# A change to a kernel

A Trainium2 kernel in raw Bass. Each change is traced through the code before it is run; then its result is given, and at the end why.

## The inputs

From the reference program:

~~~python
D_MODEL = 1024
BATCH = 1
SEQ = 512
DEPTH = 2
CHUNK = 64
N_META = 16
BLOCK_Q = 128
EPS = 1e-6
SB_HEADS = 8
SB_HEAD_DIM = D_MODEL // 16
SB_WIDTH = SB_HEADS * SB_HEAD_DIM
CONV_CH = D_MODEL // 2
CONV_K = 3
IN_COLS = 3 * SB_WIDTH + 3 * CONV_CH
POOL_WINDOWS = (2, 4, 8, 16)
POOL_CH = D_MODEL // len(POOL_WINDOWS)
PEER_HEADS = 8
PEER_NKEYS = 128
PEER_N = PEER_NKEYS * PEER_NKEYS
PEER_TOPK = 16
PEER_HALF = 128
PEER_TOKEN_BLOCK = 128
N_EVEN = (DEPTH + 1) // 2
N_ODD = DEPTH // 2
kernel_name = 'hybrid_stickbreak_conv_pool_peer_encoder'
_drawn_inputs = setup_inputs
def setup_inputs(seed: int = 0) -> dict:
    key = jax.random.key(seed)
    ks = jax.random.split(key, 16)
    f32 = jnp.float32
    nrm = lambda k, shape, scale: jax.random.normal(k, shape, f32) * scale
    gain = lambda k, shape: 1.0 + 0.02 * jax.random.normal(k, shape, f32)
    return {
        'x': nrm(ks[0], (BATCH, SEQ, D_MODEL), 1.0),
        'meta_tokens': nrm(ks[1], (N_META, D_MODEL), 1.0),
        'even_norm_g': gain(ks[2], (N_EVEN, D_MODEL)),
        'even_w_in': nrm(ks[3], (N_EVEN, D_MODEL, IN_COLS), D_MODEL ** -0.5),
        'even_q_norm_g': gain(ks[4], (N_EVEN, SB_HEAD_DIM)),
        'even_k_norm_g': gain(ks[5], (N_EVEN, SB_HEAD_DIM)),
        'even_conv_w': nrm(ks[6], (N_EVEN, CONV_K, CONV_CH), CONV_K ** -0.5),
        'even_w_out': nrm(ks[7], (N_EVEN, SB_WIDTH + CONV_CH, D_MODEL), (SB_WIDTH + CONV_CH) ** -0.5),
        'odd_norm_g': gain(ks[8], (N_ODD, D_MODEL)),
        'odd_pool_w': nrm(ks[9], (N_ODD, len(POOL_WINDOWS), POOL_CH, POOL_CH), POOL_CH ** -0.5),
        'odd_pool_scale': gain(ks[10], (N_ODD, D_MODEL)),
        'ffn_norm_g': gain(ks[11], (DEPTH, D_MODEL)),
        'peer_w_query': nrm(ks[12], (DEPTH, D_MODEL, PEER_HEADS * 2 * PEER_HALF), D_MODEL ** -0.5),
        'peer_sub_keys': nrm(ks[13], (DEPTH, 2, PEER_HEADS, PEER_NKEYS, PEER_HALF), PEER_HALF ** -0.5),
        'peer_u': nrm(ks[14], (DEPTH, PEER_N, D_MODEL), D_MODEL ** -0.5),
        'peer_v': nrm(ks[15], (DEPTH, PEER_N, D_MODEL), PEER_HEADS ** -0.5),
    }
def setup_inputs(seed=0):
    import zlib
    import numpy as np
    out = dict(_drawn_inputs(seed))
    spreads = {}
    factors = {'even_q_norm_g': 4.287,
     'even_k_norm_g': 3.897,
     'odd_norm_g': 10.816,
     'odd_pool_scale': 10.066,
     'ffn_norm_g': 2.998}
    for name, (base, spread) in spreads.items():
        noise = np.random.default_rng([zlib.crc32(name.encode()), seed]).standard_normal(out[name].shape)
        drawn = base * np.exp(spread * noise) if base else spread * noise
        out[name] = __import__('jax').numpy.asarray(drawn.astype(out[name].dtype))
    for name, factor in factors.items():
        out[name] = (out[name] * factor).astype(out[name].dtype)
    return out
~~~

## The kernel

This version passes the check below. Parts that the changes do not touch are left out, as marked.

~~~python
import itertools
import numpy as np
import concourse.bass as bass
from concourse import mybir
from contextlib import ExitStack
F32 = mybir.dt.float32
BF16 = mybir.dt.bfloat16
U32 = mybir.dt.uint32
ALU = mybir.AluOpType
ACT = mybir.ActivationFunctionType
AX = mybir.AxisListType
P = 128
# ... lines 13 to 18 left out
HEADS = 8
# ... lines 20 to 24 left out
TOPK = 16
EXPERTS = NKEYS * NKEYS
CHUNK = 16
# ... lines 28 to 67 left out
        before = [n for n in range(self.row) if ORDER[n] == self.group]
# ... lines 69 to 80 left out
def program(nc, x, x_T, x_cat, meta_tokens, mixer_small, even_w_in, even_w_out, odd_norm_g, odd_pool_w, odd_pool_scale, ffn_norm_g, peer_w_query,
# ... lines 82 to 84 left out
    with ctx:
# ... lines 86 to 96 left out
        psum = ctx.enter_context(nc.psum_tensor("psum", [P, 8, 512], F32))
# ... lines 98 to 153 left out
        sv = sb("sv", [P, LISTS, TOPK])
        si = sb("si", [P, LISTS, TOPK], U32)
        sif = sb("sif", [P, LISTS, TOPK])
        tv = sb("tv", [P, 2, TOPK])
        tpos = sb("tpos", [P, 2, TOPK], U32)
        ta = sb("ta", [P, 2, TOPK], U32)
        tb = sb("tb", [P, 2, TOPK], U32)
        ia = sb("ia", [P, 2, TOPK])
        ib = sb("ib", [P, 2, TOPK])
        iota16 = sb("iota16", [P, TOPK])
        top_s = sb("top_s", [P, P])
        top_i = sb("top_i", [P, P])
        soft = sb("soft", [P, P])
# ... lines 167 to 198 left out
        QUERY_BANK, LATE_BANK = psum[:, 4, :], psum[:, 5, :]
# ... lines 200 to 278 left out
        s_gate = sem("gates_ready")
        s_midx = sem("meta_indices_selected")
        s_gateT = sem("meta_gates_selected")
        s_mgate = sem("meta_gates_copied")
# ... lines 283 to 298 left out
        s_meta_rows = sem("meta_rows_repeated")
# ... lines 300 to 323 left out
        def score_banks(pair, heads, bank, n):
            first = score_bank(pair, heads[0], bank)
            return psum[:, first:first + len(heads), 0:n]
# ... lines 327 to 459 left out
        def expert_constants(pool):
            nc.gpsimd.iota(iota16[:, :], pattern=[[1, TOPK]], base=0, channel_multiplier=0,
# ... lines 462 to 751 left out
        def late_bank(i):
            return psum[:, 3, :] if i in (4, 6) else LATE_BANK
        BANK_FREE = {4: 2, 5: 2, 6: 3, 7: 4, 8: 6, 9: 7}
        def project_tensor(pe, i):
            t, half = PROJECTED[i // 2], i % 2
            c = slice(512 * half, 512 * half + 512)
            dst = psum[0:rows_of(t), i, :] if i < 4 else late_bank(i)
            if i >= 4:
                pe.wait_ge(s_mix, BANK_FREE[i])
                pe.wait_ge(s_read, 1)
                wait(pe, s_q, 1 if i == 5 else 0)
                pe.wait_ge(s_x[t], 16)
                nc.tensor.matmul(dst, ident[:, :], hres[:, t, c], start=True, stop=False)
            for k in range(KD):
                last = nc.tensor.matmul(dst, catT[:, k, cols_of(t)], w_out_sb[:, k, c], start=(i < 4 and k == 0), stop=(k == KD - 1))
            last.then_inc(s_proj, 1)
# ... lines 768 to 785 left out
        def take_projected(act, i):
            act.wait_ge(s_proj, i - 1)
            t, half = PROJECTED[i // 2], i % 2
            nc.scalar.copy(hres[:, t, 512 * half:512 * half + 512], late_bank(i)).then_inc(s_mix, 1)
        def mixer_scalar(act):
# ... lines 791 to 864 left out
            def meta_residual():
# ... lines 866 to 869 left out
                norm_scalar(act, 0, META, META_ROWS)
# ... lines 871 to 903 left out
        def mixer_vector(dve):
# ... lines 905 to 980 left out
            def softplus(pair, heads, segment):
# ... lines 982 to 987 left out
                def keep_causal(v, first, rows=P):
                    n = v.shape[-1]
                    mask = causal[0:rows, first:first + n].unsqueeze(1).to_broadcast([rows, len(heads), n])
# ... lines 991 to 1053 left out
            for pair in range(1, HEAD_PAIRS):
# ... lines 1055 to 1059 left out
                if pair < HEAD_PAIRS - 1:
                    copy_qk_last(pair + 1)
                    if pair == 1:
                        norm_vector(dve, 0, META, META_ROWS, 0)
# ... lines 1064 to 1066 left out
        def norm_scalar(act, job, n, src):
            wait(act, s_hb, job)
            if not (isinstance(job, int) and job < 2):
                act.wait_ge(s_qT_ps, first_piece(job) - 1)
            apart(act)
            nc.scalar.activation(squares[0:n, :], src, ACT.Square, accum_out=ss[0:n, 0:1]).then_inc(s_hsq, 1)
            act.wait_ge(s_hsq, 2 * job + 1)
            nc.scalar.activation(rstd[0:n, 0:1], ss[0:n, 0:1], ACT.Ln, scale=1.0 / D, bias=eps_col[0:n, :]).then_inc(s_hsq, 1)
            act.wait_ge(s_hsq, 2 * job + 2)
            nc.scalar.activation(rstd[0:n, 0:1], rstd[0:n, 0:1], ACT.Exp, scale=-0.5).then_inc(s_hguess, 1)
# ... lines 1077 to 1085 left out
        def norm_vector(dve, job, n, src, layer):
            dve.wait_ge(s_hguess, job + 1)
            newton(dve, Steps(dve, s_hnewton, (NEWTON + 1) * job), rstd[0:n, 0:1], ss[0:n, 0:1], D, rstd[0:n, 0:1], s_hnewton)
            dve.wait_ge(s_hnewton, (NEWTON + 1) * (job + 1))
            dve.wait_ge(s_ffng, 16 * (layer + 1))
            hb_free(dve, job)
            nc.vector.scalar_tensor_tensor(out=hb_of(job)[0:n, :], in0=src, scalar=rstd[0:n, 0:1], in1=ffn_g[0:n, :],
                                           op0=ALU.mult, op1=ALU.mult).then_inc(s_hb, 1)
            dve.wait_ge(s_hb, job + 1)
# ... lines 1095 to 1120 left out
                for g in range(BLOCKS):
                    nc.tensor.matmul(rows_for((f + 1) % 2)[BLOCK * g:BLOCK * g + BLOCK, c],
                                     ident[:, BLOCK * b:BLOCK * b + BLOCK], hb_of(job)[:, c],
                                     start=True, stop=True).then_inc(s_fill, 1)
        def start_tensor(pe, job, n, layer):
            pe.wait_ge(s_hb, job + 1)
            if isinstance(job, int) and job == 0:
                for k in range(KD):
                    last = nc.tensor.transpose(FB[:, n * k:n * k + n], hb_of(job)[0:n, P * k:P * k + P], ident[0:n, 0:n])
                last.then_inc(s_hbT_ps, 1)
                return
            pe.wait_ge(s_keys, 16 * (layer + 1))
            pe.wait_ge(s_wq, 16 * (KD - WQ_EARLY + KD * layer))
            if isinstance(job, int) and job == 2:
                pe.wait_ge(s_read, first_piece(2))
            elif not isinstance(job, int) or job > 2:
                pe.wait_ge(s_routed, first_piece(job) + 1)
            wait(pe, s_hbT, 2 * job)
            wait(pe, s_qT, first_piece(job))
            for k in range(KD):
                last = nc.tensor.transpose((FA, FB)[k // 4][:, n * (k % 4):n * (k % 4) + n], hb_of(job)[0:n, P * k:P * k + P],
                                           ident[0:n, 0:n])
            last.then_inc(s_hbT_ps, 1)
        def query_tensor(pe, piece, s, n, k0, k1, dst):
            for k in range(k0, k1):
                ins = nc.tensor.matmul(dst[0:n, :], hbT[:, k, 0:n], wq[:, k, bass.ts(s, 512)],
                                       start=(k == 0), stop=(k == KD - 1))
            if k1 == KD:
                ins.then_inc(s_q_ps, 1)
        def query_scalar(act, piece, n, src):
            act.wait_ge(s_q_ps, piece + 1)
            nc.scalar.copy(q_sb[0:n, :], src[0:n, :]).then_inc(s_q, 1)
        def queryT_tensor(pe, piece, n):
            pe.wait_ge(s_q, piece)
            apart(pe)
            for i in range(LISTS):
                last = nc.tensor.transpose(FB[:, n * i:n * i + n], q_sb[0:n, P * i:P * i + P], ident[0:n, 0:n])
            last.then_inc(s_qT_ps, 1)
        def queryT_scalar(act, piece, n):
            act.wait_ge(s_qT_ps, piece)
            nc.scalar.copy(q_T[:, :, 0:n], FB[:, 0:LISTS * n].rearrange("p (a n) -> p a n", a=LISTS)).then_inc(s_qT, 1)
        GROUPS = HEADS // 2
        def meta_queries_tensor(pe, k0, k1):
            pe.wait_ge(s_hbT, 2)
            if k0 == 0:
                pe.wait_ge(s_wq_first, 16 * WQ_EARLY)
            else:
                pe.wait_ge(s_wq, 16 * (KD - WQ_EARLY))
            for k in range(k0, k1):
                for g in range(GROUPS):
                    last = nc.tensor.matmul(FB[32 * g:32 * g + 32, :], hbT[:, k, 0:32], wq[:, k, 512 * g:512 * g + 512],
                                            start=(k == 0), stop=(k == KD - 1))
                    if k == KD - 1:
                        last.then_inc(s_meta_q_ps, 1)
        def meta_turned_tensor(pe):
            pe.wait_ge(s_meta_q, 1)
            for i in range(LISTS):
                last = nc.tensor.transpose(FB[:, P * i:P * i + P], q_sb[:, P * i:P * i + P], ident[:, :])
            last.then_inc(s_q_ps, 1)
        def meta_scores_tensor(pe):
            pe.wait_ge(s_qT, 1)
            pe.wait_ge(s_keys, 16)
            for i in range(LISTS):
                for g in range(GROUPS):
                    last = nc.tensor.matmul(FB[32 * g:32 * g + 32, P * i:P * i + P], q_T[:, i, 32 * g:32 * g + 32],
                                            keysT[:, LISTS * g + i, :], start=True, stop=True)
                    if i == LISTS - 1 and g < GROUPS - 1:
                        last.then_inc(s_spread, 1)
            last.then_inc(s_sc, 1)
        def meta_query_scalar(act):
            act.wait_ge(s_meta_q_ps, GROUPS)
            nc.scalar.copy(q_sb[:, :], FB).then_inc(s_meta_q, 1)
# ... lines 1193 to 1199 stand in the diff
            last.then_inc(done, 1)
        def meta_indices_vector(dve):
            dve.wait_ge(s_midx, 1)
            nc.vector.tensor_scalar(idxT[:, cols(0)], META_IDX, 0.0, None, ALU.add).then_inc(s_idx, 1)
        def meta_gates_vector(dve):
            dve.wait_ge(s_gateT, 1)
            nc.vector.tensor_copy(gateT[:, cols(0)], META_GATE).then_inc(s_mgate, 1)
        def meta_rows_tensor(pe):
            pe.wait_ge(s_setup, SETUP_STEPS)
            pe.wait_ge(s_hd, 1)
            for half in range(2):
                last = nc.tensor.matmul(meta_rows[:, half, :], spread[:, :], meta_hf[:, 512 * half:512 * half + 512],
                                        start=True, stop=True)
            last.then_inc(s_meta_rows, 1)
        def scores_tensor(pe, piece, s, n):
            pe.wait_ge(s_qT, piece + 1)
            for i in range(LISTS):
                lists = keysT[:, bass.ds(LISTS * s + i, 1), :].rearrange("p a k -> p (a k)")
                last = nc.tensor.matmul(FA[0:n, P * i:P * i + P], q_T[:, i, 0:n], lists, start=True, stop=True)
            last.then_inc(s_sc, 1)
        s_read = sem("key_scores_read")
        s_meta_q_ps = sem("meta_queries_multiplied")
        s_meta_q = sem("meta_queries_copied")
        s_spread = sem("meta_scores_ready")
        s_routed_in = sem("key_numbers_as_floats")
        s_onehot = sem("onehot_step")
        def topk_stages(dve, piece, s, n, meta=False):
            c = Steps(dve, s_topk, TOPK_STEPS * piece)
            e = Steps(dve, s_onehot, 8 * piece)
            r = slice(0, n)
            lists = [(FB if meta else FA)[r, P * i:P * i + P] for i in range(LISTS)]
            works = [work[r, P * i:P * i + P] for i in range(LISTS)]
            cands = [cand[r, 256 * h:256 * h + 256] for h in range(2)]
            cworks = [work[r, 256 * h:256 * h + 256] for h in range(2)]
            cand4 = cand[r, :].rearrange("p (h a b) -> p h a b", h=2, a=TOPK)
            work4 = work[r, :].rearrange("p (h a b) -> p h a b", h=2, a=TOPK)
            def best8(vals, src):
                c.settle()
                apart(dve)
                for i in range(len(src)):
                    c.did(nc.vector.max(vals[r, i, 0:8], src[i]))
            def numbers8(vals, idx, src, dst, done=None):
                c.settle()
                apart(dve)
                for i in range(len(src)):
                    c.did(nc.vector.max_index(idx[r, i, 0:8], vals[r, i, 0:8], src[i]))
                for i in range(len(src)):
                    ins = nc.vector.match_replace(dst[i], vals[r, i, 0:8], src[i], -3e38)
                    if done is not None and i == len(src) - 1:
                        ins.then_inc(done, 1)
                    else:
                        c.did(ins)
            def next8(vals, dst):
                c.settle()
                apart(dve)
                for i in range(len(dst)):
                    c.did(nc.vector.max(vals[r, i, 8:16], dst[i]))
            def next_numbers8(vals, idx, dst):
                c.settle()
                apart(dve)
                for i in range(len(dst)):
                    c.did(nc.vector.max_index(idx[r, i, 8:16], vals[r, i, 8:16], dst[i]))
            def lists_best():
                if meta:
                    dve.wait_ge(s_spread, GROUPS - 1)
                dve.wait_ge(s_sc, piece + 1)
                apart(dve)
                for i in range(LISTS):
                    c.did(nc.vector.max(sv[r, i, 0:8], lists[i]))
            def lists_numbers():
                numbers8(sv, si, lists, works, s_read)
                dve.wait_ge(s_read, piece + 1)
            def sums():
                c.settle()
                v = sv[r, :, :].rearrange("p (h a) k -> p h a k", a=2)
                for h in range(2):
                    c.did(nc.vector.tensor_tensor(cand4[:, h], v[:, h, 0, :].unsqueeze(2).to_broadcast([n, TOPK, TOPK]),
                                                  v[:, h, 1, :].unsqueeze(1).to_broadcast([n, TOPK, TOPK]), ALU.add))
                nc.vector.tensor_copy(sif[r, :, :], si[r, :, :]).then_inc(s_routed_in, 1)
            def split_places():
                c.settle()
                nc.vector.tensor_copy(top_s[r, bass.ts(s, 2 * TOPK)], tv[r, :, :].rearrange("p a b -> p (a b)"))
                c.did(nc.vector.tensor_scalar(ta[r, :, :], tpos[r, :, :], 4, None, ALU.logical_shift_right))
                c.did(nc.vector.tensor_scalar(tb[r, :, :], tpos[r, :, :], TOPK - 1, None, ALU.bitwise_and))
                c.settle()
                for src, hot in ((ta, cand4), (tb, work4)):
                    for h in range(2):
                        e.did(nc.vector.tensor_tensor(hot[:, h], src[r, h, :].unsqueeze(2).to_broadcast([n, TOPK, TOPK]),
                                                      iota16[r, :].unsqueeze(1).to_broadcast([n, TOPK, TOPK]), ALU.is_equal))
            def look_up():
                e.settle()
                dve.wait_ge(s_routed_in, piece + 1)
                for a_, hot in ((0, cand4), (1, work4)):
                    for h in range(2):
                        e.did(nc.vector.tensor_tensor(hot[:, h], hot[:, h],
                                                      sif[r, 2 * h + a_, :].unsqueeze(1).to_broadcast([n, TOPK, TOPK]), ALU.mult))
# ... lines 1296 to 1299 left out
            def number():
                c.settle()
                nc.vector.scalar_tensor_tensor(out=top_i[r, bass.ts(s, 2 * TOPK)], in0=ia[r, :, :].rearrange("p a b -> p (a b)"),
# ... lines 1303 to 1309 left out
        TOPK_STAGES = 13
        def counted(job):
            return 1 if isinstance(job, int) and job == 0 else job
        def piece_indices(dve, s):
            c = slice(2 * TOPK * s, 2 * TOPK * s + 2 * TOPK)
            nc.vector.tensor_scalar(idxT[:, c], top_i[:, c], 0.0, None, ALU.add).then_inc(s_piece, 1)
            t3 = top_s[:, c].rearrange("p (h k) -> p h k", k=TOPK)
            s3 = soft[:, c].rearrange("p (h k) -> p h k", k=TOPK)
            if s == 0:
                dve.wait_ge(s_gateT, 1)
            nc.vector.tensor_tensor(s3, t3, t3[:, :, 0:1].to_broadcast([P, 2, TOPK]), ALU.subtract).then_inc(s_plog, 1)
        def piece_exponentials(act, s):
            act.wait_ge(s_plog, s + 1)
            c = slice(2 * TOPK * s, 2 * TOPK * s + 2 * TOPK)
            nc.scalar.activation(soft[:, c], soft[:, c], ACT.Exp).then_inc(s_pexp, 1)
        def piece_gates(dve, s):
            h = slice(2 * s, 2 * s + 2)
            c = slice(2 * TOPK * s, 2 * TOPK * s + 2 * TOPK)
            s3 = soft[:, c].rearrange("p (h k) -> p h k", k=TOPK)
            dve.wait_ge(s_pexp, s + 1)
            t = Steps(dve, s_pstep, 3 * s)
            t.did(nc.vector.tensor_reduce(soft_sum[:, h], s3, AX.X, ALU.add))
            t.settle()
            t.did(nc.vector.reciprocal(soft_r[:, h], soft_sum[:, h]))
            t.settle()
            t.did(nc.vector.tensor_tensor(gateT[:, c].rearrange("p (h k) -> p h k", k=TOPK), s3,
                                          soft_r[:, h].unsqueeze(2).to_broadcast([P, 2, TOPK]), ALU.mult))
            t.settle()
        def logits_vector(dve, job, n, heads=HEADS):
            r = slice(0, n)
            dve.wait_ge(s_routed, first_piece(job + 1) + 1)
            t3 = top_s[r, 0:TOPK * heads].rearrange("p (h k) -> p h k", k=TOPK)
            s3 = soft[r, 0:TOPK * heads].rearrange("p (h k) -> p h k", k=TOPK)
            nc.vector.tensor_tensor(s3, t3, t3[:, :, 0:1].to_broadcast([n, heads, TOPK]), ALU.subtract).then_inc(s_exp_in, 1)
        def gates_vector(dve, job, n, heads=HEADS):
            r = slice(0, n)
            s3 = soft[r, 0:TOPK * heads].rearrange("p (h k) -> p h k", k=TOPK)
            dve.wait_ge(s_exp, counted(job))
            c = Steps(dve, s_tail, GATE_STEPS * (counted(job) - 1))
            c.did(nc.vector.tensor_reduce(soft_sum[r, 0:heads], s3, AX.X, ALU.add))
            c.settle()
            c.did(nc.vector.reciprocal(soft_r[r, 0:heads], soft_sum[r, 0:heads]))
            c.settle()
            nc.vector.tensor_tensor(s3, s3, soft_r[r, 0:heads].unsqueeze(2).to_broadcast([n, heads, TOPK]), ALU.mult).then_inc(s_gate, 1)
        def cols(u):
            return slice(2 * P, 2 * P + META) if isinstance(u, int) and u == 0 else bass.ds(CHUNK * ((u + 15) % 16), CHUNK)
        def tables_vector(dve, job, n, layer):
            dve.wait_ge(s_gate, counted(job))
# ... lines 1358 to 1361 left out
            nc.vector.tensor_copy(gateT[:, bass.ds(col, n)], soft[:, 0:n]).then_inc(s_gtab, 1)
            nc.vector.tensor_scalar(idxT[:, bass.ds(col, n)], top_i[:, 0:n], float(EXPERTS * layer), None,
                                    ALU.add).then_inc(s_idx, 1)
        def tail_scalar(act, job, n, heads=HEADS):
            act.wait_ge(s_exp_in, counted(job))
            nc.scalar.activation(soft[0:n, 0:TOPK * heads], soft[0:n, 0:TOPK * heads], ACT.Exp).then_inc(s_exp, 1)
# ... lines 1368 to 1464 left out
        def batch_rows(m):
            j, c, rows = BATCHES[m]
            first = CHUNK * number(j, c)
            return first + rows[0], first + rows[-1] + 1
# ... lines 1469 to 1527 left out
        def open_block(pe, j, b):
# ... lines 1529 to 1532 left out
            for n in range(PARTS):
                nc.tensor.matmul(block_part(b, n), ident[:, block_rows(b)], tile_of(j % XT)[:, part_cols(n)],
# ... lines 1535 to 1554 left out
        def staged_cells(u, table, staging):
            c = (u - 1) % TILE_CHUNKS
            col = P * ((u - 1) // TILE_CHUNKS % 2) + 2 * TOPK * (c // 2)
# ... lines 1558 to 1570 left out
        def stage_gates(act, u, par):
            j, c = (u - 1) // TILE_CHUNKS, (u - 1) % TILE_CHUNKS
            if j == 0:
                act.wait_ge(s_pstep, 3 * (c // 2 + 1))
            else:
                act.wait_ge(s_gtab, j)
            if u > 2:
                act.wait_ge(s_gmul, QUADS * (u - 1))
            for cell, entry in staged_cells(u, gateT, gate_u[par]):
                nc.scalar.copy(cell, entry).then_inc(s_gate_u, 1)
        s_gmul = sem("gated_dots_ready")
        def columns_scalar(act, j, c, hooks=()):
            u = number(j, c)
            par = 0 if j is None else (1 + c) % 2
            for i in range(CHUNK):
                b, rows = batch(j, c, i)
                m, n = QUADS * u + b, len(rows)
                if i == rows[0]:
                    act.wait_ge(s_garg, m + 1)
                    wait(act, s_weight, m)
                    if m < EARLY_BATCHES:
                        nc.scalar.activation(ge[:, 0:n], ga[:, 0:n], ACT.Exp, scale=-GELU_B).then_inc(s_gexp, 1)
                    else:
                        nc.scalar.activation(ge[:, 0:n], ga[:, 0:n], ACT.Exp, scale=-GELU_B).then_inc(s_gact, 1)
                        act.wait_ge(s_gact, 2 * (m - EARLY_BATCHES) + 1)
                        nc.scalar.activation(ge[:, 0:n], ge[:, 0:n], ACT.Ln, bias=1.0).then_inc(s_gact, 1)
                        act.wait_ge(s_gact, 2 * (m - EARLY_BATCHES) + 2)
                        nc.scalar.activation(ge[:, 0:n], ge[:, 0:n], ACT.Exp, scale=-1.0).then_inc(s_gexp, 1)
                    act.wait_ge(s_weight, m + 1)
                wait(act, s_acc, PARTS * (CHUNK * u + i + 1 - W_SLOTS))
                base = fold if j is None else block_fold
                nc.scalar.activation(w_col[:, i % W_SLOTS, 0:base.shape[-1]], base[:, :], ACT.Copy,
                                     scale=weight[par][:, i:i + 1]).then_inc(s_wcol, 1)
                at_token(hooks, i)
# ... lines 1605 to 1650 left out
        def gelu_weights(pool, m):
# ... lines 1652 to 1657 left out
            else:
                pool.wait_ge(s_mgate, 1)
# ... lines 1660 to 1668 left out
        def dots_vector(dve, j, c, hooks=()):
            u = number(j, c)
            par = 0 if j is None else (1 + c) % 2
            for i in range(CHUNK):
                at = Place(j, i if j is None else CHUNK * c + i)
                b, rows_now = batch(j, c, i)
                m = QUADS * u + b
                if i == 0 and u > 1:
                    dve.wait_ge(s_gmul, QUADS * (u - 1))
                dve.wait_ge(s_ring[at.group], 16 * (at.uses + 1))
                if j is None:
                    rows = meta_rows.rearrange("p a b -> p (a b)")
                else:
                    f = (TILE_ROWS * j + CHUNK * c + i) // RUN
                    rows = rows_for((f + 1) % 2)
                    if i % RUN == 0:
                        dve.wait_ge(s_fill, FILL_STEPS * (f + 1))
                cell = u_cell(at)
                nc.vector.scalar_tensor_tensor(out=cell, in0=cell, scalar=1.0, in1=rows,
                                               op0=ALU.mult, op1=ALU.mult, accum_out=dot[par][:, i:i + 1]).then_inc(s_dot, 1)
                if i == rows_now[0] and 1 <= m <= EARLY_BATCHES:
                    if i > 0:
                        early_weights(dve, u, m - 1, par, batch(j, c, i - 1)[1])
                    else:
                        early_weights(dve, u - 1, m - 1, 1 - par, range(CHUNK - QUAD, CHUNK))
                if i == rows_now[-1] and m < EARLY_BATCHES:
                    dve.wait_ge(s_dot, CHUNK * u + i + 1)
                    early_argument(dve, m, par, rows_now)
                at_token(hooks, i)
        def tile_of(slot, n=P):
            return hres[0:n, bass.ds(slot, 1), :].rearrange("p a d -> p (a d)")
        LAST = 2 * XT - 1
        FILL_AHEAD = 12
        TAKE_AT = 4
        def rows_for(half):
            return hd[:, bass.ds(half, 1), :].rearrange("p a d -> p (a d)")
        def of_chunk(hooks, c):
            return [(at - CHUNK * c, f) for at, f in hooks if CHUNK * c <= at < CHUNK * c + CHUNK]
        TOOK, TURNED, TURN_TOOK, SCORE, SORT = 3, 4, 7, 8, 15
        QUERIED = (7, 27, 47, 67)
        def routing_tensor(pe, job, queried=QUERIED, first=0):
            def query(p, s, k):
                def step():
                    if k == 0:
                        pe.wait_ge(s_hbT, 2 * job + 2)
                        pe.wait_ge(s_qT, p)
                    query_tensor(pe, p, s, P, k, k + 1, FB)
                return step
            def score(p, s):
                pe.wait_ge(s_read, p)
                scores_tensor(pe, p, s, P)
            hooks = []
            for n, at in enumerate(queried):
                s = first + n
                p = first_piece(job) + s
                hooks += [(at + 1 - KD + k, query(p, s, k)) for k in range(KD)]
                hooks += [(at + TURNED, lambda p=p: queryT_tensor(pe, p, P)),
                          (at + SCORE, lambda p=p, s=s: score(p, s))]
            return hooks
        def routing_scalar(act, job, queried=QUERIED, first=0):
            hooks = []
            for n, at in enumerate(queried):
                p = first_piece(job) + first + n
                hooks += [(at + TOOK, lambda p=p: query_scalar(act, p, P, FB)),
                          (at + TURN_TOOK, lambda p=p: queryT_scalar(act, p, P))]
            return hooks
        def routing_vector(dve, job, queried=QUERIED, first=0, done=None):
            hooks = []
            for n, at in enumerate(queried):
                s = first + n
                stages = topk_stages(dve, first_piece(job) + s, s, P)
                hooks += [(at + SORT + i, stages[i]) for i in range(TOPK_STAGES)]
                if done is not None:
                    hooks += [(at + SORT + TOPK_STAGES, lambda s=s: done(dve, s))]
            return hooks
        def tables_hooks(dve, job, layer, at):
            return [(at, lambda: logits_vector(dve, job, P)), (at + 3, lambda: gates_vector(dve, job, P)),
                    (at + 4, lambda: tables_vector(dve, job, P, layer))]
        def start_stages_tensor(pe, job, k, at=88):
            if k is None:
                return [(at + 10, lambda: start_tensor(pe, job, P, 0))]
            return ([(at + 4 + g, lambda g=g: pool_diff_tensor(pe, k, job, g)) for g in range(4)] +
                    [(at + 12 + g, lambda g=g: pool_mix_tensor(pe, k, g)) for g in range(4)] +
                    [(at + 26, lambda: start_tensor(pe, job, P, 1))])
        def start_stages_scalar(act, job, k, src, at=88):
            def norm():
                if k is not None:
                    act.wait_ge(s_padd, k)
                norm_scalar(act, job, P, src)
            if k is None:
                return [(at, norm), (at + 14, lambda: transposed_scalar(act, job, P))]
            return [(at, lambda: pool_norm_scalar(act, k, job, P, src)), (at + 11, lambda: pool_scalar(act, k, job)),
                    (at + 22, norm), (at + 30, lambda: transposed_scalar(act, job, P))]
        def start_stages_vector(dve, job, k, src, at=88):
            if k is None:
                return [(at + 16, lambda: norm_vector(dve, job, P, src, 0))]
# ... lines 1765 to 1771 stand in the diff
        @block.sync
        def _(sp_):
            mixer_sync(sp_)
            gain_sync(sp_, 0)
            wq_sync(sp_, 0, 0, WQ_EARLY)
            wq_sync(sp_, 0, WQ_EARLY, KD)
            keys_sync(sp_, 0)
            odd_weights_sync(sp_)
            meta_prev_sync(sp_)
            wq_sync(sp_, 1, 0, KD)
            keys_sync(sp_, 1)
            gain_sync(sp_, 1)
            for t in range(XT - 1):
                sp_.wait_ge(s_yadd, TAKEN * (XT + t + 1))
                sp_.dma_start(out[0, P * t:P * t + P, :], hres[:, t, :]).then_inc(s_out, 16)
            for pair in range(2):
                n = P // 2
                sp_.wait_ge(s_yadd, TAKEN * LAST + TAKEN // 2 * (pair + 1))
                sp_.dma_start(out[0, P * (XT - 1) + n * pair:P * (XT - 1) + n * pair + n, :],
                              hres[n * pair:n * pair + n, XT - 1, :]).then_inc(s_out, 16)
            sp_.wait_ge(s_out, 16 * (XT + 1))
        @block.gpsimd
        def _(pool):
            n = mixer_constants(pool)
            assert n == MIXER_CONSTANTS
            mixer_values(pool)
            pool.wait_ge(s_meta_rows, 1)
            gather_pool(pool, None, 0)
            def tile(j):
                for c in range(TILE_CHUNKS):
                    if j == 0 and c == EARLY_TILE_ROWS // CHUNK:
                        rows = EARLY_TILE_ROWS % CHUNK
                        gather_pool(pool, j, c, range(rows))
                        late_constants(pool)
                        gather_pool(pool, j, c, range(rows, CHUNK))
                    else:
                        gather_pool(pool, j, c)
                    if j == 1 and c < len(WINDOWS):
                        band_of_window(pool, c)
            for j in range(LAST + 1):
                tile(j)
            gelu_rest(pool)
        @block.scalar
        def _(act):
            mixer_scalar(act)
            def first_query(s):
                query_scalar(act, first_piece(1) + s, P, (LATE_BANK, QUERY_BANK)[s])
                queryT_scalar(act, first_piece(1) + s, P)
            tail_scalar(act, 0, P, 2)
            act.wait_ge(s_idx, 1)
            stage_u(act, 0, 0)
            act.wait_ge(s_mix, 2)
# ... lines 1824 to 1831 stand in the diff
                stage_u(act, 1, 1)
            def tile(j, hooks, more=True):
                if j == 0:
                    take_meta_sum(act)
                else:
                    hooks = list(hooks) + [(TAKE_AT, lambda: take_blocks(act, nc.scalar.copy, j - 1, 1))]
                hooks = list(hooks) + [(TILE_ROWS - 2 * RUN + TAKE_AT, lambda: take_blocks(act, nc.scalar.copy, j, 0))]
                for c in range(TILE_CHUNKS):
                    stage = []
                    if more or c < TILE_CHUNKS - 1:
                        def next_indices(c=c):
                            if c == TILE_CHUNKS - 1:
                                act.wait_ge(s_idx, j + 2)
                            if isinstance(j, int) and j == 0 and c % 2 and c < TILE_CHUNKS - 1:
                                act.wait_ge(s_piece, (c + 1) // 2 + 1)
                            stage_u(act, number(j, c) + 1, c % 2)
                        stage = [(0, next_indices),
                                 (8, lambda c=c: stage_gates(act, number(j, c) + 1, c % 2))]
                    columns_scalar(act, j, c, stage + of_chunk(hooks, c))
            def iteration(j, start=()):
# ... lines 1852 to 1864 stand in the diff
                 routing_scalar(act, 2, FIRST_QUERIED) + [(104, lambda: tail_scalar(act, 2, P))] +
                 start_stages_scalar(act, 3, None, tile_of(2), FIRST_START))
            iteration(1, start_stages_scalar(act, 4, None, tile_of(3)))
            iteration(2, start_stages_scalar(act, 5, 1, tile_of(0)))
            for j in range(3, LAST - 1):
                iteration(j, start_stages_scalar(act, j + 3, j - 1, tile_of(j - 2)))
            iteration(LAST - 1)
            tile(LAST, (), more=False)
            take_blocks(act, nc.scalar.copy, LAST, 1, (0, 1))
        @block.vector
        def _(dve):
            mixer_vector(dve)
            dve.wait_ge(s_iota, 1)
            nc.vector.memset(tv[:, :, :], 0.0).then_inc(s_routed, 1)
# ... lines 1879 to 1889 stand in the diff
            def tile(j, hooks):
                for c in range(TILE_CHUNKS):
                    dots_vector(dve, j, c, of_chunk(hooks, c))
            def iteration(j, layer, start=()):
                tile(j, routing_vector(dve, j + 2) + tables_hooks(dve, j + 2, layer, 96) + list(start))
# ... lines 1895 to 1907 stand in the diff
                 start_stages_vector(dve, 3, None, tile_of(2), FIRST_START) + [(122, lambda: fold_gain_vector(dve))])
            iteration(1, 0, start_stages_vector(dve, 4, None, tile_of(3)))
            iteration(2, 0, start_stages_vector(dve, 5, 1, tile_of(0)))
            for j in range(3, LAST - 1):
                iteration(j, 1, start_stages_vector(dve, j + 3, j - 1, tile_of(j - 2)))
            iteration(LAST - 1, 1)
            tile(LAST, ())
            take_blocks(dve, nc.vector.tensor_copy, LAST, 1, (2, 3))
        @block.tensor
        def _(pe):
            mixer_tensor(pe)
            project_tensor(pe, 2)
# ... lines 1920 to 1941 stand in the diff
                                       for g in range(2, RUNS + 2 if j < LAST else RUNS)]
                for c in range(TILE_CHUNKS):
                    sums_tensor(pe, j, c, of_chunk(hooks, c))
            def iteration(j, start=()):
                tile(j, routing_tensor(pe, j + 2) + list(start))
            pe.wait_ge(s_setup, SETUP_STEPS)
            open_meta_sum(pe)
            early = routing_tensor(pe, 1, META_QUERIED, 2)
            rows = ([n // 2 for n in range(16)] + [8, 9] + [11, 12, 13, 14, 15] +
                    [CHUNK + n for n in range(4)] + [CHUNK + 5 + n for n in range(PRODUCT_STEPS)])
            assert len(rows) == 4 * PRODUCT_STEPS
            products = [(row, lambda n=n: project_step(pe, n)) for n, row in enumerate(rows)]
            meta_sums_tensor(pe, of_chunk(products, 0) + [(8, lambda: fill_tensor(pe, 0)),
                                             (CHUNK + RUN - FILL_AHEAD, lambda: fill_tensor(pe, 1))] + of_chunk(early, 0))
            tile(0, [(at - CHUNK, f) for at, f in early if at >= CHUNK] + [(at - CHUNK, f) for at, f in products if at >= CHUNK] +
                 [(15, lambda: pe.wait_ge(s_mix, 2 * XT)), (25, lambda: start_tensor(pe, 2, P, 0))] +
                 routing_tensor(pe, 2, FIRST_QUERIED) + start_stages_tensor(pe, 3, None, FIRST_START))
            iteration(1, start_stages_tensor(pe, 4, None))
            iteration(2, start_stages_tensor(pe, 5, 1))
            for j in range(3, LAST - 1):
                iteration(j, start_stages_tensor(pe, j + 3, j - 1))
            iteration(LAST - 1)
            tile(LAST, ())
_INS = ["x", "x_T", "x_cat", "meta_tokens", "mixer_small", "even_w_in", "even_w_out",
        "odd_norm_g", "odd_pool_w", "odd_pool_scale", "ffn_norm_g", "peer_w_query", "keys_T", "peer_uv", "peer_vu"]
def kernel(**inputs):
    import concourse.bacc as bacc
    from concourse.bass_utils import run_bass_kernel_spmd
    nc = bacc.Bacc("TRN2", target_bir_lowering=False, num_devices=1, dynamic_dma_scratch_size=4096)
    arrays, args = {}, []
    inputs = dict(inputs)
    keys = np.asarray(inputs["peer_sub_keys"])
    inputs["keys_T"] = keys.transpose(0, 4, 2, 1, 3).reshape(2, P, 2 * HEADS, NKEYS)
    inputs["x_cat"] = np.concatenate([inputs["meta_tokens"], inputs["x"][0]])
    inputs["x_T"] = inputs["x_cat"].T
    inputs["mixer_small"] = np.concatenate(
        [np.asarray(inputs["even_norm_g"][0]).reshape(KD, P).T] +
        [np.tile(np.asarray(inputs[name][0]), P // DH)[:, None] for name in ("even_q_norm_g", "even_k_norm_g")] +
        [np.asarray(inputs["even_conv_w"][0]).reshape(3, 4, P).transpose(2, 0, 1).reshape(P, 12)], axis=1)
    inputs["peer_uv"] = np.concatenate([inputs["peer_u"], inputs["peer_v"]], axis=2)
    inputs["peer_vu"] = np.concatenate([inputs["peer_v"], inputs["peer_u"]], axis=2)
    for name in _INS:
        a = np.ascontiguousarray(inputs[name])
        arrays[f"in_{name}"] = a
        args.append(nc.dram_tensor(f"in_{name}", a.shape, mybir.dt.from_np(a.dtype), kind="ExternalInput").ap())
    out = nc.dram_tensor("out", (1, SEQ, D), F32, kind="ExternalOutput").ap()
    program(nc, *args, out)
    r = run_bass_kernel_spmd(nc, [arrays], core_ids=[0])
    return r.results[0]["out"]
~~~

## The check

Each version is built for the chip and then run in the instruction-level simulator with its race detector on. The run must end, and the outputs must be finite and agree with the reference within bounds. A version can fail by a data race, a semaphore race, a deadlock, NaN or inf, wrong values, a read of memory that it has not written, or a refusal by the build. The simulator fills memory that was never written with NaN and refuses most reads of bytes that still belong to an earlier tile.

## Change 1, to the kernel above

~~~diff
--- before.py
+++ after.py
@@ -1193,7 +1193,7 @@
         def meta_turned_scalar(act):
             act.wait_ge(s_q_ps, 1)
             nc.scalar.copy(q_T[:, :, :], FB.rearrange("p (a n) -> p a n", a=LISTS)).then_inc(s_qT, 1)
-        META_IDX, META_GATE = QUERY_BANK[:, 0:TOPK], QUERY_BANK[:, TOPK:2 * TOPK]
+        META_IDX, META_GATE = QUERY_BANK[:, 0:TOPK], LATE_BANK[:, 0:TOPK]
         def meta_select_tensor(pe, table, dst, done):
             for e in range(2):
                 last = nc.tensor.matmul(dst, sel[:, e, :], table[:, TOPK * e:TOPK * e + TOPK], start=(e == 0), stop=(e == 1))
@@ -1765,7 +1765,8 @@
             return [(at + 8, lambda: pool_norm_vector(dve, k, P, src, job)), (at + 23, lambda: pool_vector(dve, k, src, job)),
                     (at + 30, lambda: norm_vector(dve, job, P, src, 1))]
         META_QUERIED = (13, 29)
-        SECOND_SORT = 8
+        FIRST_SORT = 4
+        SECOND_SORT = FIRST_SORT + 8
         FIRST_QUERIED = (36, 50, 64, 78)
         FIRST_START = 92
         block = ctx.enter_context(nc.Block())
@@ -1824,8 +1825,8 @@
             norm_scalar(act, 1, P, tile_of(0))
             transposed_scalar(act, 1, P)
             first_query(0)
+            first_query(1)
             take_projected(act, 4)
-            first_query(1)
             take_projected(act, 5)
             def first_indices():
                 act.wait_ge(s_piece, 1)
@@ -1852,13 +1853,13 @@
                 tile(j, routing_scalar(act, j + 2) + [(94, lambda: tail_scalar(act, j + 2, P))] + list(start))
             act.wait_ge(s_setup, SETUP_STEPS)
             early = routing_scalar(act, 1, META_QUERIED, 2)
-            columns_scalar(act, None, 0, [(4, first_indices), (5, lambda: piece_exponentials(act, 0)),
+            columns_scalar(act, None, 0, [(7, first_indices), (9, lambda: piece_exponentials(act, 0)),
                                           (5, lambda: take_projected(act, 6)), (10, lambda: take_projected(act, 7)),
-                                          (12, lambda: stage_gates(act, 1, 1))] +
+                                          (15, lambda: stage_gates(act, 1, 1))] +
                            of_chunk(early, 0))
             tile(0, [(at - CHUNK, f) for at, f in early if at >= CHUNK] +
                  [(4, lambda: take_projected(act, 8)), (14, lambda: take_projected(act, 9)),
-                  (4, lambda: piece_exponentials(act, 1)), (22, lambda: norm_scalar(act, 2, P, tile_of(1))),
+                  (8, lambda: piece_exponentials(act, 1)), (22, lambda: norm_scalar(act, 2, P, tile_of(1))),
                   (24, lambda: piece_exponentials(act, 2)), (28, lambda: transposed_scalar(act, 2, P)),
                   (30, lambda: pool_norm_scalar(act, 0, 3, META, META_ROWS)),
                   (40, lambda: piece_exponentials(act, 3))] +
@@ -1879,11 +1880,11 @@
             dve.wait_ge(s_routed, 1)
             for stage in topk_stages(dve, 0, 0, P, meta=True):
                 stage()
-            dve.wait_ge(s_meta_rows, 1)
             logits_vector(dve, 0, P, 2)
+            gates_vector(dve, 0, P, 2)
             dve.wait_ge(s_v_in, HEAD_PAIRS)
             meta_indices_vector(dve)
-            gates_vector(dve, 0, P, 2)
+            meta_gates_vector(dve)
             add_projected(dve, 2)
             add_projected(dve, 3)
             norm_vector(dve, 1, P, tile_of(0), 0)
@@ -1895,13 +1896,13 @@
             dve.wait_ge(s_meta_rows, 1)
             first = topk_stages(dve, first_piece(1), 0, P)
             second = topk_stages(dve, first_piece(1) + 1, 1, P)
-            early = ([(i // 2, first[i]) for i in range(TOPK_STAGES)] + [(7, lambda: piece_indices(dve, 0))] +
+            early = ([(FIRST_SORT + i // 2, first[i]) for i in range(TOPK_STAGES)] + [(FIRST_SORT + 7, lambda: piece_indices(dve, 0))] +
                      [(SECOND_SORT + i, second[i]) for i in range(TOPK_STAGES)] +
                      [(SECOND_SORT + TOPK_STAGES, lambda: piece_indices(dve, 1))] +
                      routing_vector(dve, 1, META_QUERIED, 2, piece_indices))
-            dots_vector(dve, None, 0, [(0, lambda: meta_gates_vector(dve))] + of_chunk(early, 0) + [(11, lambda: piece_gates(dve, 0))])
+            dots_vector(dve, None, 0, of_chunk(early, 0) + [(15, lambda: piece_gates(dve, 0))])
             tile(0, [(at - CHUNK, f) for at, f in early if at >= CHUNK] +
-                 [(9, lambda: piece_gates(dve, 1)), (28, lambda: norm_vector(dve, 2, P, tile_of(1), 0)),
+                 [(13, lambda: piece_gates(dve, 1)), (28, lambda: norm_vector(dve, 2, P, tile_of(1), 0)),
                   (32, lambda: piece_gates(dve, 2)), (37, lambda: pool_norm_vector(dve, 0, META, META_ROWS)),
                   (47, lambda: piece_gates(dve, 3))] +
                  routing_vector(dve, 2, FIRST_QUERIED) + tables_hooks(dve, 2, 0, 107) +
@@ -1920,22 +1921,21 @@
             meta_rows_tensor(pe)
             pe.wait_ge(s_routed, 2)
             meta_select_tensor(pe, top_i, META_IDX, s_midx)
+            pe.wait_ge(s_gate, 1)
+            meta_select_tensor(pe, soft, META_GATE, s_gateT)
             project_tensor(pe, 3)
-            project_tensor(pe, 4)
             start_tensor(pe, 1, P, 0)
             pe.wait_ge(s_hbT, 4)
             def first_query(s):
                 query_tensor(pe, first_piece(1) + s, s, P, 0, KD, (LATE_BANK, QUERY_BANK)[s])
-                if s == 0:
-                    pe.wait_ge(s_gate, 1)
-                    meta_select_tensor(pe, soft, META_GATE, s_gateT)
                 queryT_tensor(pe, first_piece(1) + s, P)
                 pe.wait_ge(s_read, first_piece(1) + s)
                 scores_tensor(pe, first_piece(1) + s, s, P)
+            pe.wait_ge(s_mgate, 1)
             first_query(0)
             pe.wait_ge(s_idx, 1)
-            pe.wait_ge(s_mgate, 1)
             first_query(1)
+            project_tensor(pe, 4)
             project_tensor(pe, 5)
             def tile(j, hooks):
                 hooks = list(hooks) + [(RUN * g - FILL_AHEAD, lambda g=g: fill_tensor(pe, RUNS * j + g))
~~~

### Trace

**Step 1. The hunks in order.**
- META_GATE moves from QUERY_BANK (bank 4, columns 16 to 31) to LATE_BANK (bank 5, columns 0 to 15). META_IDX stays in bank 4.
- FIRST_SORT = 4 is new. SECOND_SORT stays 12 − 4 + 4, so it changes from 8 to 12.
- ACT prologue: `first_query(1)` moves ahead of `take_projected(act, 4)`.
- ACT hooks in the meta chunk: first_indices 4→7, piece_exponentials(0) 5→9, stage_gates 12→15. In tile 0, piece_exponentials(1) goes 4→8.
- DVE prologue: the wait on s_meta_rows is dropped before logits, gates_vector moves up, and meta_gates_vector moves into the prologue.
- DVE hooks: the first sort starts at row 4 instead of row 0, piece_indices(0) moves to row 11, and piece_gates move to 15 and 13.
- PE prologue: the gate selection moves up behind the index selection. project 4 goes behind `first_query(1)`. The s_mgate wait goes ahead of `first_query(0)`.

**Step 2. Bank 5 as META_GATE.** Could query 0 overwrite the gates before they are read? The writer is `meta_select_tensor(pe, soft, META_GATE, s_gateT)`, after `pe.wait_ge(s_gate, 1)`. The reader is `meta_gates_vector`, which waits for s_gateT 1 and increments s_mgate. PE then does `pe.wait_ge(s_mgate, 1)` before `first_query(0)` writes LATE_BANK, so the bank is handed over. The two selections use different banks and each begins with `start=(e == 0)`. For bank 4, `pe.wait_ge(s_idx, 1)` still stands ahead of `first_query(1)`. Whether bank 5 had an earlier reader in the mixer is in lines left out.

**Step 3. The prologue of DVE against PE.** DVE runs the meta sort, logits and gates (s_gate 1 after ACT's `tail_scalar(act, 0, P, 2)`), then `dve.wait_ge(s_v_in, HEAD_PAIRS)`, indices and gates. PE has issued the index selection after s_routed 2, then waits for s_gate 1, which needs only DVE and ACT's tail. ACT issues tail_scalar before its wait on s_idx. There is no cycle. The dropped s_meta_rows wait reappears ahead of `dots_vector` as `dve.wait_ge(s_meta_rows, 1)`. `add_projected(dve, 2)` and `add_projected(dve, 3)` come later on DVE, and PE reaches project 3 after s_gate without needing s_mgate first.

**Step 4. project 4 after both queries.** It writes psum bank 3 behind `pe.wait_ge(s_mix, BANK_FREE[4])` = 2, and `first_query(1)` does not touch bank 3. project 5 writes bank 5 behind s_q ≥ 1, that is, after ACT copied query 0 out. The banks are guarded. What remains is the order of events: project 4 and project 5 now both stand behind `first_query(1)` on PE.

**Step 5. What `first_query(1)` waits for.** Numbers: the meta piece is 0, so first_piece(1) = 1. This fits `queryT_tensor`, which waits for s_q ≥ piece while the meta job counts on s_meta_q. For s = 0, PE waits for s_read ≥ 1, which the meta sort supplied. For s = 1, `pe.wait_ge(s_read, first_piece(1) + s)` is s_read ≥ 2. The second increment comes from `lists_numbers` of `first`, that is `numbers8(sv, si, lists, works, s_read)`. No other sort runs in between.

**Step 6. When DVE issues that stage.** The hooks are `(FIRST_SORT + i // 2, first[i])`. Stages 0 and 1 are therefore at row 4; they were at row 0. `at_token(hooks, i)` stands at the end of the loop body, after the dot and after the early-weight block. Row 4's hooks can only run when everything above them in row 4 is past.

**Step 7. What row 4 does above its hooks.** With CHUNK 16 and QUADS batches to a chunk (`range(CHUNK - QUAD, CHUNK)` is a whole last batch), batches are four rows long by their name; the constants themselves are left out. So rows 0 to 3 are m = 0, and row 4 is rows_now[0] of m = 1. `if i == rows_now[0] and 1 <= m <= EARLY_BATCHES` holds, and i > 0, so `early_weights(dve, u, 0, par, ...)` is issued. Its body is left out, but its input is fixed by the printed side: ACT makes ge for batch 0 with `.then_inc(s_gexp, 1)` and then sits on `act.wait_ge(s_weight, m + 1)`. The weights of batch 0 must therefore follow ACT's Exp of batch 0. Row 3 only issued `early_argument`, which feeds s_garg.

**Step 8. When ACT issues that Exp.** It is in `columns_scalar(act, None, 0, ...)`, row 0. Ahead of it on ACT come `first_query(0)`, `first_query(1)`, `take_projected(act, 4)` and `take_projected(act, 5)`. The copies for both queries can finish: PE's query 1 and its transpose precede PE's wait on s_read. Then `act.wait_ge(s_proj, i - 1)` asks for s_proj 3, the increment of project 4. By the wait values, projects 2, 3, 4, 5 supply 1, 2, 3, 4.

**Step 9. Closing the loop.** Is there a way out of the following chain?
- PE: in `first_query(1)`, s_read is 1 and 2 is wanted. project 4 and 5 stand behind it.
- ACT: in `take_projected(act, 4)`, s_proj is 2 and 3 is wanted. The Exp of batch 0 stands behind it.
- DVE: at row 4, early weights of batch 0 want the Exp. The sort that raises s_read to 2 stands behind them.

The Trainium skill states that VectorE and ScalarE queues are strict FIFO and that matmuls start and complete in program order, so nothing is pulled past these waits. Before the change, the sort ran at row 0, ahead of any early weight, so s_read reached 2 without ACT. Even with only `take_projected(act, 5)` behind the query, row 4 would close the same loop through project 5.

**Step 10. The remaining places.** ACT row 7's first_indices wants piece_indices(0) at DVE row 11. DVE passes row 8 with ACT's Exp of row 4, so it reaches row 11, and row 12 then needs ACT row 8. That is consistent. ACT row 9 wants s_plog from DVE row 11; ACT already needs DVE row 12 for batch 2's weight, so it is met. stage_gates at ACT row 15 wants piece_gates(0) at DVE row 15. This comes after DVE's row 15 dot, and batch 3's Exp is at ACT row 12, whose weight comes at DVE's next chunk, row 0, so it closes. These spacings agree with batches of four.

**Step 11. Weighing.** Bank reuse is ordered by s_mgate, s_idx and s_q. The three-engine cycle of step 9 does not depend on timing. It rests on a batch length of four and on early weights needing ge, both of which the printed lines imply. The forecast is a hang with PE at s_read, ACT at s_proj and DVE at the weights of batch 0.

Verdict before the run: it deadlocks (chance of passing: 9 in 100).

### Result

The version deadlocked.

~~~text
DeadlockException: Deadlock detected!
simulate(): machine quiescent with 9 timeline(s) still parked — deadlock:
  Core 0: DVE waits for ACT, ACT waits for PE, PE waits for DVE.
  Core 0: DVE is stuck at I-17267 (TensorScalarPtr, kernel.py:1630): gelu_exponential_ready (Sem226) is 0 and must be >= 1. ACT I-10940 (Activation, kernel.py:1592) would add 1, but comes 3 instructions after I-10935, where ACT is stuck; 264 more instructions would add to it.
  Core 0: ACT is stuck at I-10935 (TensorCopy, kernel.py:789): out_projected (Sem172) is 2 and must be >= 3. PE I-23326 (Matmult, kernel.py:766) would add 1, but comes 14 instructions after I-23310, where PE is stuck; 5 more instructions would add to it.
  Core 0: PE is stuck at I-23310 (EventSemaphore, just before kernel.py:1218): key_scores_read (Sem235) is 1 and must be >= 2. DVE I-17288 (MatchReplace, kernel.py:1247) would add 1, but comes 17 instructions after I-17267, where DVE is stuck; 31 more instructions would add to it.
  Core 0: PL is stuck at I-274 (EventSemaphore, just before kernel.py:1455): slot_summed (Sem229) is 0 and must be >= 4. PE I-23347 (Matmult, kernel.py:1516) would add 1, but comes 31 instructions after I-23310, where PE is stuck; 4159 more instructions would add to it.
  Core 0: SP is stuck at I-101 (DMACopy, kernel.py:423):
~~~

## Trying a fix

Step 9 found this loop: DVE at Sem226 (0 of 1), ACT at Sem172 (2 of 3), PE at Sem235 (1 of 2). `FIRST_SORT = 4` set it off. The repair must raise `s_read` before row 4's early weights; row 3 does so and keeps the new PE order.

~~~diff
--- before.py
+++ after.py
@@ -1766,5 +1766,5 @@
                     (at + 30, lambda: norm_vector(dve, job, P, src, 1))]
         META_QUERIED = (13, 29)
-        FIRST_SORT = 4
+        FIRST_SORT = 3
         SECOND_SORT = FIRST_SORT + 8
         FIRST_QUERIED = (36, 50, 64, 78)
~~~

Stages 0 and 1 now follow row 3's dot and argument, neither of which needs ACT. PE can then finish both projections and ACT can reach batch 0. `piece_indices(0)` moves to row 10, three rows past ACT's hook at 7, as before the change. The second sort starts at row 11, after the first ends. A ring wait or the new use of bank 5 could hide another fault, but the older spacing makes passing likely. Chance of passing: 86 in 100.

The patched version passed the check.

The pass confirms that the patch cures the loop: `s_read` rises before row 4's weights. It was not run on a chip. It gives up one row of each of the two sorts' delay. "neither of which needs ACT" is too wide: the dots wait on `s_ring` for gathers, which by its name need ACT's earlier `stage_u(act, 0, 0)` (the gather's lines are left out), and `early_argument` is left out, so that half was a guess. The message shows DVE past both while ACT was still stuck. "The repair must raise `s_read`" is too strict: issuing projects 4 and 5 ahead of the `s_read` wait would also break the loop, untested.

## Why change 1 failed

The rule comes from the code: on an in-order engine, a wait must not stand ahead of an increment that its own fulfilment needs through other engines. Before the change, the sort's first two stages at row 0 protected these lines; project 5 already stood behind `first_query(1)`. The Trainium skill's page on debugging hangs names unsatisfiable semaphore waits as a cause, so a chip would hang too.

The trace in hindsight. The forecast was right, and step 9 decided it.

False words: step 1, "SECOND_SORT stays 12 − 4 + 4": it is `FIRST_SORT + 8` = 12, up from 8. Step 9, "s_read reached 2 without ACT": the first sort waits for s_sc 2, whose scores wait for s_qT 2, from ACT's `queryT_scalar` in `first_query(0)`; what it did not need was ACT's Exp or the takes of projects 4 and 5.

Step 7 rested on left-out lines for batches of four and for the body of `early_weights`. The message confirms that DVE waits for the Exp ahead of the s_read increment. The patched version ran through the later rows of step 10 with both sorts one row earlier; the failing version's own spacing there was never reached.

To carry over. When a PE block, the ACT copies that take its result and a DVE stage are all moved in order, list for each engine the waits that now stand ahead of the increments the others need, down to whether a hook runs before or after that row's own waits.
